# Lower per-expert slot limit for the mixture-of-experts dispatch, with the remaining tokens served by the overflow passes

A Trainium2 kernel in raw Bass, reviewed for correctness before it was run.

## The reference

~~~python
import math
import jax, jax.numpy as jnp
from jax import lax
import numpy as np
D_MODEL = 1024
BATCH = 1
SEQ = 256
DEPTH = 1
ATTN_HEADS = 8
HEAD_DIM = 64
ATTN_WIDTH = ATTN_HEADS * HEAD_DIM
Q_BLOCK = 128
POOL_WINDOWS = (2, 4, 8, 16)
POOL_GROUPS = len(POOL_WINDOWS)
POOL_WIDTH = D_MODEL - ATTN_WIDTH
POOL_GROUP_DIM = POOL_WIDTH // POOL_GROUPS
IN_WIDTH = 3 * ATTN_WIDTH + ATTN_HEADS + POOL_WIDTH
N_EXPERT_GROUPS = 4
EXPERTS_PER_GROUP = 8
TOP_K_EXPERT = 2
D_EXPERT = 256
N_MOD = 6
EPS = 1e-6
NEG_INF = -1e30
FGATE_BIAS_INIT = 3.0
def rmsnorm(x, g):
    xf = x.astype(jnp.float32)
    y = xf * lax.rsqrt(jnp.mean(xf * xf, axis=-1, keepdims=True) + EPS)
    return (y * g.astype(jnp.float32)).astype(x.dtype)
def modulate(h, shift, scale):
    return h * (1.0 + scale[:, None, :]) + shift[:, None, :]
def forgetting_attention(q, k, v, log_f):
    B, S, H, dh = q.shape
    nb = S // Q_BLOCK
    qh = q.transpose(0, 2, 1, 3)
    kh = k.transpose(0, 2, 1, 3)
    vh = v.transpose(0, 2, 1, 3)
    F = jnp.cumsum(log_f, axis=1).transpose(0, 2, 1)
    q_blocks = qh.reshape(B, H, nb, Q_BLOCK, dh).transpose(2, 0, 1, 3, 4)
    fq_blocks = F.reshape(B, H, nb, Q_BLOCK).transpose(2, 0, 1, 3)
    starts = jnp.arange(nb, dtype=jnp.int32) * Q_BLOCK
    key_pos = jnp.arange(S, dtype=jnp.int32)
    scale = 1.0 / math.sqrt(dh)
    def one_block(args):
        qb, fqb, start = args
        s = jnp.einsum('bhqd,bhkd->bhqk', qb, kh).astype(jnp.float32) * scale
        s = s + fqb[..., None] - F[:, :, None, :]
        qpos = start + jnp.arange(Q_BLOCK, dtype=jnp.int32)
        causal = key_pos[None, :] <= qpos[:, None]
        s = jnp.where(causal[None, None], s, NEG_INF)
        p = jax.nn.softmax(s, axis=-1).astype(vh.dtype)
        return jnp.einsum('bhqk,bhkd->bhqd', p, vh)
    out = lax.map(one_block, (q_blocks, fq_blocks, starts))
    return out.transpose(1, 0, 3, 2, 4).reshape(B, S, H * dh)
def trailing_mean(cs, w):
    S = cs.shape[1]
    prev = jnp.pad(cs[:, :S - w], ((0, 0), (w, 0), (0, 0)))
    cnt = jnp.minimum(jnp.arange(1, S + 1), w).astype(jnp.float32)
    return (cs - prev) / cnt[None, :, None]
def multiscale_pool(u, w_pool, pool_scale):
    B, S, _ = u.shape
    ug = u.reshape(B, S, POOL_GROUPS, POOL_GROUP_DIM)
    cs = jnp.cumsum(ug.astype(jnp.float32), axis=1)
    pooled = jnp.stack(
        [trailing_mean(cs[:, :, g, :], w) for g, w in enumerate(POOL_WINDOWS)], axis=2)
    diff = (pooled - ug.astype(jnp.float32)).astype(u.dtype)
    mixed = jnp.einsum('bsgc,gcd->bsgd', diff, w_pool)
    return mixed.reshape(B, S, POOL_WIDTH) * pool_scale
def hierarchical_moe(h, w_rg, b_rg, w_re, b_re, w_gate, w_up, w_down):
    lg = jnp.matmul(h, w_rg).astype(jnp.float32) + b_rg
    pg = jax.nn.softmax(lg, axis=-1)
    top_p, top_g = lax.top_k(pg, 1)
    le = jnp.einsum('td,gde->tge', h, w_re).astype(jnp.float32) + b_re
    le_sel = jnp.take_along_axis(le, top_g[:, :, None], axis=1)[:, 0]
    ev, ei = lax.top_k(le_sel, TOP_K_EXPERT)
    ew = jax.nn.softmax(ev, axis=-1)
    e_comb = jnp.sum(jax.nn.one_hot(ei, EXPERTS_PER_GROUP, dtype=jnp.float32) * ew[..., None], axis=1)
    g_comb = jax.nn.one_hot(top_g[:, 0], N_EXPERT_GROUPS, dtype=jnp.float32) * top_p
    comb = (g_comb[:, :, None] * e_comb[:, None, :]).astype(h.dtype)
    y = jnp.zeros_like(h)
    for g in range(N_EXPERT_GROUPS):
        a = jnp.einsum('td,edf->tef', h, w_gate[g])
        b = jnp.einsum('td,edf->tef', h, w_up[g])
        act = jax.nn.silu(a) * b * comb[:, g, :, None]
        y = y + jnp.einsum('tef,efd->td', act, w_down[g])
    return y
def first_inputs(seed: int = 0) -> dict:
    key = jax.random.key(seed)
    ks = jax.random.split(key, 20)
    f32 = jnp.float32
    D, L = D_MODEL, DEPTH
    G, E, F = N_EXPERT_GROUPS, EXPERTS_PER_GROUP, D_EXPERT
    def nrm(k, shape, scale):
        return jax.random.normal(k, shape, f32) * scale
    return {
        "x": nrm(ks[0], (BATCH, SEQ, D), 1.0),
        "c": nrm(ks[1], (BATCH, D), 1.0),
        "norm_mix_g": 1.0 + nrm(ks[2], (L, D), 0.02),
        "norm_ffn_g": 1.0 + nrm(ks[3], (L, D), 0.02),
        "norm_final_g": 1.0 + nrm(ks[4], (D,), 0.02),
        "w_ada": nrm(ks[5], (L, D, N_MOD * D), 0.5 * D ** -0.5),
        "b_ada": nrm(ks[6], (L, N_MOD * D), 0.02),
        "w_in": nrm(ks[7], (L, D, IN_WIDTH), D ** -0.5),
        "b_fgate": FGATE_BIAS_INIT + nrm(ks[8], (L, ATTN_HEADS), 0.1),
        "w_pool": nrm(ks[9], (L, POOL_GROUPS, POOL_GROUP_DIM, POOL_GROUP_DIM), POOL_GROUP_DIM ** -0.5),
        "pool_scale": 1.0 + nrm(ks[10], (L, POOL_WIDTH), 0.1),
        "w_out": nrm(ks[11], (L, D, D), D ** -0.5),
        "w_router_group": nrm(ks[12], (L, D, G), D ** -0.5),
        "b_router_group": nrm(ks[13], (L, G), 0.01),
        "w_router_expert": nrm(ks[14], (L, G, D, E), D ** -0.5),
        "b_router_expert": nrm(ks[15], (L, G, E), 0.01),
        "w_expert_gate": nrm(ks[16], (L, G, E, D, F), D ** -0.5),
        "w_expert_up": nrm(ks[17], (L, G, E, D, F), D ** -0.5),
        "w_expert_down": nrm(ks[18], (L, G, E, F, D), F ** -0.5),
    }
def first_block(x, c, norm_mix_g, norm_ffn_g, norm_final_g, w_ada, b_ada, w_in, b_fgate,
              w_pool, pool_scale, w_out, w_router_group, b_router_group, w_router_expert,
              b_router_expert, w_expert_gate, w_expert_up, w_expert_down):
    B, S, D = x.shape
    split_pts = [ATTN_WIDTH, 2 * ATTN_WIDTH, 3 * ATTN_WIDTH, 3 * ATTN_WIDTH + ATTN_HEADS]
    c_act = jax.nn.silu(c)
    for l in range(DEPTH):
        mod = jnp.matmul(c_act, w_ada[l]) + b_ada[l]
        sh_m, sc_m, gt_m, sh_f, sc_f, gt_f = jnp.split(mod, N_MOD, axis=-1)
        h = modulate(rmsnorm(x, norm_mix_g[l]), sh_m, sc_m)
        proj = jnp.matmul(h, w_in[l])
        q, k, v, f_logit, u = jnp.split(proj, split_pts, axis=-1)
        q = q.reshape(B, S, ATTN_HEADS, HEAD_DIM)
        k = k.reshape(B, S, ATTN_HEADS, HEAD_DIM)
        v = v.reshape(B, S, ATTN_HEADS, HEAD_DIM)
        log_f = jax.nn.log_sigmoid(f_logit.astype(jnp.float32) + b_fgate[l].astype(jnp.float32))
        attn_out = forgetting_attention(q, k, v, log_f)
        pool_out = multiscale_pool(u, w_pool[l], pool_scale[l])
        mix = jnp.matmul(jnp.concatenate([attn_out, pool_out.astype(attn_out.dtype)], axis=-1), w_out[l])
        x = x + gt_m[:, None, :] * mix
        h = modulate(rmsnorm(x, norm_ffn_g[l]), sh_f, sc_f)
        ffn = hierarchical_moe(h.reshape(B * S, D), w_router_group[l], b_router_group[l],
                               w_router_expert[l], b_router_expert[l], w_expert_gate[l],
                               w_expert_up[l], w_expert_down[l])
        x = x + gt_f[:, None, :] * ffn.reshape(B, S, D)
    return rmsnorm(x, norm_final_g)
CHUNK = 64
SB_HEADS = 8
SB_HEAD_DIM = 64
SB_WIDTH = SB_HEADS * SB_HEAD_DIM
HG_HEADS = 4
HG_HEAD_DIM = 128
HG_WIDTH = HG_HEADS * HG_HEAD_DIM
N_BRANCH = 2
D_FF = 4 * D_MODEL
IN_COLS = 3 * SB_WIDTH + 4 * HG_WIDTH + N_BRANCH * D_MODEL
def rmsnorm_2(x, g):
    xf = x.astype(jnp.float32)
    y = xf * lax.rsqrt(jnp.mean(xf * xf, axis=-1, keepdims=True) + EPS)
    return y * g.astype(jnp.float32)
def split_heads(t, n_heads):
    b, s, w = t.shape
    return t.reshape(b, s, n_heads, w // n_heads).transpose(0, 2, 1, 3)
def merge_heads(t):
    b, h, s, d = t.shape
    return t.transpose(0, 2, 1, 3).reshape(b, s, h * d)
def stick_breaking_attention(q, k, v):
    b, h, s, dh = q.shape
    nb = s // Q_BLOCK
    scale = dh ** -0.5
    qb = q.reshape(b, h, nb, Q_BLOCK, dh).transpose(2, 0, 1, 3, 4)
    kpos = jnp.arange(s)
    def block(args):
        qi, i = args
        qpos = i * Q_BLOCK + jnp.arange(Q_BLOCK)
        z = jnp.einsum('bhqd,bhkd->bhqk', qi, k) * scale
        mask = kpos[None, :] < qpos[:, None]
        log_beta = jax.nn.log_sigmoid(z)
        log_rem = jnp.where(mask, log_beta - z, 0.0)
        between = lax.cumsum(log_rem, axis=3, reverse=True) - log_rem
        w = jnp.where(mask, jnp.exp(log_beta + between), 0.0)
        return jnp.einsum('bhqk,bhkd->bhqd', w, v)
    out = lax.map(block, (qb, jnp.arange(nb)))
    return out.transpose(1, 2, 0, 3, 4).reshape(b, h, s, dh)
def hgrn2_chunkwise(q, k, v, log_f):
    b, h, s, dk = q.shape
    dv = v.shape[-1]
    nc = s // CHUNK
    def to_chunks(t):
        return t.reshape(b, h, nc, CHUNK, t.shape[-1]).transpose(2, 0, 1, 3, 4)
    qc, kc, vc, gc = to_chunks(q), to_chunks(k), to_chunks(v), to_chunks(log_f)
    causal = jnp.arange(CHUNK)[:, None] >= jnp.arange(CHUNK)[None, :]
    def step(state, inp):
        qi, ki, vi, gi = inp
        bcum = jnp.cumsum(gi, axis=2)
        diff = bcum[:, :, :, None, :] - bcum[:, :, None, :, :]
        decay = jnp.exp(jnp.where(causal[:, :, None], diff, -jnp.inf))
        scores = jnp.einsum('bhtd,bhsd,bhtsd->bhts', qi, ki, decay)
        o = jnp.einsum('bhts,bhse->bhte', scores, vi) \
            + jnp.einsum('bhtd,bhde->bhte', qi * jnp.exp(bcum), state)
        b_last = bcum[:, :, -1:, :]
        k_dec = ki * jnp.exp(b_last - bcum)
        state = jnp.exp(b_last[:, :, 0, :])[..., None] * state \
            + jnp.einsum('bhsd,bhse->bhde', k_dec, vi)
        return state, o
    s0 = jnp.zeros((b, h, dk, dv), jnp.float32)
    _, o = lax.scan(step, s0, (qc, kc, vc, gc))
    return o.transpose(1, 2, 0, 3, 4).reshape(b, h, s, dv)
def hybrid_layer(x, layer, norm1_g, w_in, b_gate, lb_logits, hg_norm_g, w_o_sb, w_o_hg, w_out,
                 norm2_g, w_ff1, w_ff2):
    f32 = jnp.float32
    xn = rmsnorm_2(x, norm1_g[layer])
    u = xn @ w_in[layer].astype(f32)
    c = np.cumsum([SB_WIDTH, SB_WIDTH, SB_WIDTH, HG_WIDTH, HG_WIDTH, HG_WIDTH, HG_WIDTH, D_MODEL])
    q_sb, k_sb, v_sb, f_raw, i_hg, q_hg, g_hg, gate_sb, gate_hg = jnp.split(u, list(c), axis=-1)
    o_sb = stick_breaking_attention(split_heads(q_sb, SB_HEADS), split_heads(k_sb, SB_HEADS),
                                    split_heads(v_sb, SB_HEADS))
    o_sb = merge_heads(o_sb)
    lb_all = jnp.cumsum(jax.nn.softmax(lb_logits.astype(f32), axis=0), axis=0)
    lb = lb_all[layer]
    sig = jax.nn.sigmoid(f_raw)
    f = lb + (1.0 - lb) * sig
    log_f = jnp.log(f)
    k_hg = (1.0 - lb) * jax.nn.sigmoid(-f_raw)
    o_hg = hgrn2_chunkwise(split_heads(jax.nn.silu(q_hg), HG_HEADS), split_heads(k_hg, HG_HEADS),
                           split_heads(i_hg, HG_HEADS), split_heads(log_f, HG_HEADS))
    o_hg = rmsnorm_2(o_hg, hg_norm_g[layer].reshape(HG_HEADS, 1, HG_HEAD_DIM))
    o_hg = merge_heads(o_hg) * jax.nn.silu(g_hg)
    bg = b_gate[layer].astype(f32)
    g_a = jax.nn.sigmoid(gate_sb + bg[:D_MODEL])
    g_b = jax.nn.sigmoid(gate_hg + bg[D_MODEL:])
    merged = g_a * (o_sb @ w_o_sb[layer].astype(f32)) + g_b * (o_hg @ w_o_hg[layer].astype(f32))
    h = x.astype(f32) + merged @ w_out[layer].astype(f32)
    hn = rmsnorm_2(h, norm2_g[layer])
    a = jnp.square(jax.nn.relu(hn @ w_ff1[layer].astype(f32)))
    h = h + a @ w_ff2[layer].astype(f32)
    return h
def second_inputs(seed: int = 0) -> dict:
    key = jax.random.key(seed)
    ks = jax.random.split(key, 14)
    f32 = jnp.float32
    def nrm(k, shape, fan_in):
        return jax.random.normal(k, shape, f32) * (fan_in ** -0.5)
    return {
        "x": jax.random.normal(ks[0], (BATCH, SEQ, D_MODEL), f32),
        "norm1_g": 1.0 + 0.05 * jax.random.normal(ks[1], (DEPTH, D_MODEL), f32),
        "w_in": nrm(ks[2], (DEPTH, D_MODEL, IN_COLS), D_MODEL),
        "b_gate": 0.05 * jax.random.normal(ks[3], (DEPTH, N_BRANCH * D_MODEL), f32),
        "lb_logits": 0.5 * jax.random.normal(ks[4], (DEPTH + 1, HG_WIDTH), f32),
        "hg_norm_g": 1.0 + 0.05 * jax.random.normal(ks[5], (DEPTH, HG_WIDTH), f32),
        "w_o_sb": nrm(ks[6], (DEPTH, SB_WIDTH, D_MODEL), SB_WIDTH),
        "w_o_hg": nrm(ks[7], (DEPTH, HG_WIDTH, D_MODEL), HG_WIDTH),
        "w_out": nrm(ks[8], (DEPTH, D_MODEL, D_MODEL), D_MODEL),
        "norm2_g": 1.0 + 0.05 * jax.random.normal(ks[9], (DEPTH, D_MODEL), f32),
        "w_ff1": nrm(ks[10], (DEPTH, D_MODEL, D_FF), D_MODEL),
        "w_ff2": nrm(ks[11], (DEPTH, D_FF, D_MODEL), D_FF),
        "final_g": 1.0 + 0.05 * jax.random.normal(ks[12], (D_MODEL,), f32),
    }
def second_block(x, norm1_g, w_in, b_gate, lb_logits, hg_norm_g, w_o_sb, w_o_hg, w_out,
              norm2_g, w_ff1, w_ff2, final_g):
    h = x.astype(jnp.float32)
    for layer in range(DEPTH):
        h = hybrid_layer(h, layer, norm1_g, w_in, b_gate, lb_logits, hg_norm_g, w_o_sb, w_o_hg,
                         w_out, norm2_g, w_ff1, w_ff2)
    return rmsnorm_2(h, final_g).astype(x.dtype)
def setup_inputs(seed=0):
    out = dict(first_inputs(seed))
    for name, value in second_inputs(seed + 1).items():
        if name != "x":
            out[name + "_2"] = value
    return out
def reference(
    x, c, norm_mix_g, norm_ffn_g, norm_final_g, w_ada, b_ada, w_in, b_fgate, w_pool, pool_scale,
    w_out, w_router_group, b_router_group, w_router_expert, b_router_expert, w_expert_gate,
    w_expert_up, w_expert_down, norm1_g_2, w_in_2, b_gate_2, lb_logits_2, hg_norm_g_2, w_o_sb_2,
    w_o_hg_2, w_out_2, norm2_g_2, w_ff1_2, w_ff2_2, final_g_2,
):
    x = first_block(
        x, c, norm_mix_g, norm_ffn_g, norm_final_g, w_ada, b_ada, w_in, b_fgate, w_pool,
        pool_scale, w_out, w_router_group, b_router_group, w_router_expert, b_router_expert,
        w_expert_gate, w_expert_up, w_expert_down,
    )
    return second_block(
        x, norm1_g_2, w_in_2, b_gate_2, lb_logits_2, hg_norm_g_2, w_o_sb_2, w_o_hg_2, w_out_2,
        norm2_g_2, w_ff1_2, w_ff2_2, final_g_2,
    )
_drawn_inputs = setup_inputs
def setup_inputs(seed=0):
    import zlib
    import numpy as np
    out = dict(_drawn_inputs(seed))
    spreads = {}
    factors = {'norm_mix_g': 6.121,
     'norm_ffn_g': 4.22,
     'b_fgate': 47.405,
     'b_router_group': 8.0,
     'b_router_expert': 8.0,
     'b_gate_2': 6.14,
     'lb_logits_2': 3.237,
     'hg_norm_g_2': 3.585}
    for name, (base, spread) in spreads.items():
        noise = np.random.default_rng([zlib.crc32(name.encode()), seed]).standard_normal(out[name].shape)
        drawn = base * np.exp(spread * noise) if base else spread * noise
        out[name] = __import__('jax').numpy.asarray(drawn.astype(out[name].dtype))
    for name, factor in factors.items():
        out[name] = (out[name] * factor).astype(out[name].dtype)
    return out
~~~

## The kernel before

This version passed the check below.

Parts that the change does not touch are left out, as marked.

~~~python
import concourse.bass as bass
from concourse import mybir
from contextlib import ExitStack
import numpy as np
D = 1024
NE = 32
CAP = 64
LIM = 64
PASSES = 256 // LIM
NR = 5
NS = 4
CONSTS = [("ident", 128), ("su", 128), ("ui", 128), ("ones", 128), ("neg", 256), ("negst", 128),
          ("iota1", 64), ("desc", 8), ("eid", 32), ("maskA", 8), ("eps", 1), ("hgm", 1024),
          ("reset", 256), ("st01", 128)]
NCONST = sum(n for _, n in CONSTS)
def const_table():
    p = np.arange(128)[:, None]
    f = np.arange(128)[None, :]
    t = {}
    t["ident"] = (p == f)
    t["su"] = (p < f)
    t["ui"] = -1.0 * (p >= f)
    t["ones"] = np.ones((128, 128))
    t["neg"] = np.concatenate([np.zeros((128, 128)), np.where(f <= p, 0.0, -1e30)], 1)
    t["negst"] = np.where(p < f, 0.0, -1e30)
    t["st01"] = (p < f)
    t["iota1"] = np.broadcast_to(np.where(np.arange(64) < LIM, np.arange(1, 65), -1), (128, 64))
    t["desc"] = np.broadcast_to(np.arange(8, 0, -1), (128, 8))
    t["eid"] = np.broadcast_to(np.arange(32) * CAP, (128, 32))
    t["maskA"] = (p % 8 == np.arange(8)[None, :]) & (p < 16)
    t["eps"] = np.full((128, 1), 1e-6)
    m = [p == f]
    for l in range(7):
        h = 1 << l
        m.append((p // (2 * h) == f // (2 * h)) & (p % (2 * h) < h) & (f % (2 * h) >= h))
    t["hgm"] = np.concatenate(m, 1)
    t["reset"] = np.broadcast_to((np.arange(256) % 64 != 0), (128, 256))
    return np.ascontiguousarray(np.concatenate([np.asarray(t[n], np.float32) for n, _ in CONSTS], 1))
def band_table():
    s = np.arange(256)[:, None]
    t = np.arange(256)[None, :]
    out = []
    for w in (2, 4, 8, 16):
        cnt = np.minimum(t + 1, w)
        b = np.where((s <= t) & (s > t - w), 1.0 / cnt, 0.0) - (s == t)
        out.append(b.reshape(2, 128, 256).transpose(1, 0, 2).reshape(128, 512))
    return np.ascontiguousarray(np.concatenate(out, 1).astype(np.float32))
class Line:
    def __init__(self, name, sems):
        self.name, self.sems, self.ops, self.seen = name, sems, [], {}
        self.k, self.n = 0, 0
    def wait(self, *marks):
        for m in marks:
            if m is None:
                continue
            sem, v, key = m
            if self.seen.get(key, 0) < v:
                self.seen[key] = v
                self.ops.append(lambda e, sem=sem, v=v: e.wait_ge(sem, v))
    def run(self, fn, *after):
        self.wait(*after)
        self.ops.append(fn)
    def do(self, fn, *after):
        self.wait(*after)
        if self.n >= 2000:
            self.k, self.n = self.k + 1, 0
        self.n += 1
        sem = self.sems[self.k]
        self.ops.append(lambda e: fn(e).then_inc(sem, 1))
        return (sem, self.n, (self.name, self.k))
    def emit(self, e):
        for op in self.ops:
            op(e)
def build(nc, a, out):
    fp, fr, i32 = mybir.dt.float32, mybir.dt.float32r, mybir.dt.int32
    ACT, ALU, AX = mybir.ActivationFunctionType, mybir.AluOpType, mybir.AxisListType
    root = ExitStack()
    with root:
        def tensors(ctx):
            return lambda name, shape, dt=fp: ctx.enter_context(nc.sbuf_tensor(name, shape, dt))
        def sem(name):
            return root.enter_context(nc.semaphore(name))
        sb = tensors(root)
        PE, A, V, G, S = (Line(n, [sem(f"s_{n}{i}") for i in range(3)]) for n in ("pe", "act", "dve", "pool", "sp"))
        ps = [root.enter_context(nc.psum_tensor(f"ps{i}", [128, 512], fp)) for i in range(8)]
        ydram = nc.dram_tensor("y_scratch", [NE * CAP, D], fp, kind="Internal").ap()
        class Banks:
            def __init__(self, ids, marks=None):
                self.ids, self.k = ids, 0
                self.free = {i: (marks or {}).get(i) for i in ids}
            def take(self):
                i = self.ids[self.k % len(self.ids)]
                self.k += 1
                assert self.free[i] != "held"
                PE.wait(self.free[i])
                self.free[i] = "held"
                return i
        raw = [sb(f"raw{i}", [128, 2048]) for i in range(NR)]
        whi = [sb(f"whi{i}", [128, 2048], fr) for i in range(NS)]
        wlo = [sb(f"wlo{i}", [128, 2048], fr) for i in range(NS)]
        cst = sb("cst", [128, NCONST])
        C, at = {}, 0
        for name, n in CONSTS:
            C[name] = cst[:, at:at + n]
            at += n
        X = sb("X", [128, 2, 1024])
        GT = sb("GT", [128, 2048])
        GTM, GTF = GT[:, 0:1024], GT[:, 1024:2048]
        XH = sb("XH", [128, 8, 256], fr)
        XL = sb("XL", [128, 8, 256], fr)
        XT = sb("XT", [128, 8, 256])
        cc = sb("cc", [128, 8])
        ce = sb("ce", [128, 8])
        cact = sb("cact", [128, 8])
        gcol = sb("gcol", [128, 4, 8])
        badc = sb("badc", [128, 48])
        mcol = sb("mcol", [128, 4, 8])
        acol = sb("acol", [128, 2, 8])
        ss = sb("ss", [128, 2])
        rs = sb("rs", [128, 2])
        bfg = sb("bfg", [128, 8])
        wf = sb("wf", [128, 8, 8])
        psc = sb("psc", [128, 4])
        flag = sb("flag", [1, 1], i32)
        idx = sb("idx", [128, 2, 2], i32)
        wgt = sb("wgt", [128, 2, 2])
        print('persistent', nc.sbuf_base)
        n_small = [0]
        def load(dst, src, *after):
            s = sem(f"s_ld{n_small[0]}")
            n_small[0] += 1
            S.run(lambda e: e.dma_start(dst, src).then_inc(s, 16), *after)
            return (s, 16, ("ld", n_small[0]))
        pieces = []
        s_raw = [sem(f"s_raw{i}") for i in range(NR)]
        def half(w, cb, kb):
            return w[:, 4 * kb:4 * kb + 4, 512 * cb:512 * cb + 512]
        w_in, w_out = a["w_in_t"], a["w_out_t"]
        for b in range(4):
            pieces += [("ada", a["w_ada"], b, k) for k in range(2)]
        for b in range(4):
            pieces += [("w", w_in, b, k) for k in range(2)]
        for b in (4, 5):
            pieces += [("ada", a["w_ada"], b, k) for k in range(2)]
        for b in range(2):
            pieces += [("w", w_out, b, k) for k in range(2)]
        for b in range(6, 12):
            pieces += [("ada", a["w_ada"], b, k) for k in range(2)]
        for e in range(NE + 1):
            if e < NE:
                pieces += [("exp", a["w_exp"], e, k) for k in range(2)]
            if e:
                pieces += [("exp", a["w_exp"], e - 1, 2)]
        W2ORDER = [3, 5, 4, 6, 0, 1, 2, 7, 8, 9, 10]
        for b in W2ORDER:
            pieces += [("w", a["w_in_2"], b, k) for k in range(2)]
        for b in range(2):
            pieces += [("w", a["w_o_sb_2"], b, 0), ("w", a["w_o_hg_2"], b, 0)]
        for b in range(2):
            pieces += [("w", a["w_out_2"], b, k) for k in range(2)]
        for j in range(9):
            if j < 8:
                pieces += [("w", a["w_ff1_2"], j, k) for k in range(2)]
            if j:
                pieces += [("w", a["w_ff2_2"], b, j - 1) for b in range(2)]
        landed = {}
        pe_done = {}
        split_no = {}
        split_mark = {}
        st = {"next": 0, "split": 0, "read": 0}
        def load_piece(i, after):
            if i >= len(pieces):
                return
            kind, w, b, k = pieces[i]
            if kind == "exp":
                src = w[b, :, 2048 * k:2048 * k + 2048]
                dst = raw[i % NR][:, :]
            else:
                src = half(w, b, k)
                dst = raw[i % NR][:, :].rearrange("p (c n) -> p c n", c=4)
            s = s_raw[i % NR]
            S.run(lambda e: e.dma_start(dst, src).then_inc(s, 16), after)
            landed[i] = (s, 16 * (i // NR + 1), ("raw", i % NR))
        acc_free = [None, None, None]
        acc = []
        ada = {}
        def consume():
            i = st["next"]
            if i >= len(pieces):
                return False
            kind, w, b, k = pieces[i]
            r = raw[i % NR]
            if kind == "ada":
                dst = acc[b % 3]
                m = None
                for c in range(4):
                    cc_ = cact[:, 4 * k + c:4 * k + c + 1]
                    src = r[:, 512 * c:512 * c + 512]
                    if k == 0 and c == 0:
                        m = V.do(lambda e, d=dst, s_=src, c_=cc_: e.tensor_scalar(d[:, :], s_, c_, None, ALU.mult),
                                 landed[i], ada["cact"], acc_free[b % 3])
                    else:
                        m = V.do(lambda e, d=dst, s_=src, c_=cc_: e.scalar_tensor_tensor(
                            out=d[:, :], in0=s_, scalar=c_, in1=d[:, :], op0=ALU.mult, op1=ALU.add),
                            landed[i], m or ada[b])
                ada[b] = m
                st["next"] += 1
                load_piece(i + NR, m)
# ... lines 209 to 346 left out
        FF = t1("FF", [128, 2, 32])
        TA = t1("TA", [16, 256])
        TB = t1("TB", [16, 256])
        mxs = t1("mxs", [128, 8, 2])
        sms = t1("sms", [128, 8, 2])
        TM = XT[0:16, :, :]
# ... lines 353 to 533 left out
        XNH = t2("XNH", [128, 2, 1024], fr)
        XNL = t2("XNL", [128, 2, 1024], fr)
        RL = t2("RL", [128, 2, 36])
# ... lines 537 to 540 left out
        OH = [t2(f"OH{i}", [128, 2, 32]) for i in range(2)]
        MK = t2("MK", [128, 2, 32])
        RK = t2("RK", [128, 2, 32])
        CN = t2("CN", [128, 32])
# ... lines 545 to 547 left out
        GH = [XH, t2("GH", [128, 8, 256], fr)]
        GL = [XL, t2("GL", [128, 8, 256], fr)]
        SS = [t2(f"SS{i}", [128, 2, 256], fr) for i in range(2)]
# ... lines 551 to 555 left out
        WR = t2("WR", [128, 8, 36])
        RB = t2("RB", [128, 36])
# ... lines 558 to 565 left out
        AF, BF = acol[:, 1, :], mcol[:, 2, :]
# ... lines 567 to 627 left out
        v(lambda e: e.tensor_reduce(flagf[:, :], CN[:, :], AX.X, ALU.max))
        mflag = v(lambda e: e.tensor_scalar(flag[0:1, 0:1], flagf[0:1, :], float(LIM), None, ALU.is_gt))
        ss_free = [None, None]
        def pick(g):
# ... lines 632 to 736 left out
        for i in range(2):
            v(lambda e, i=i: e.tensor_tensor(big[:, :, :], RK[:, :, :], OH[i][:, :, :], ALU.mult))
            v(lambda e: e.tensor_reduce(r2[3][:, :], big[:, :, :], AX.X, ALU.add))
            v(lambda e, i=i: e.tensor_scalar(inside[i], r2[3][:, :], float(LIM), None, ALU.is_lt))
            v(lambda e: e.tensor_scalar(r2[3][:, :], r2[3][:, :], LIM - 1.0, None, ALU.min))
            v(lambda e, i=i: e.tensor_tensor(big[:, :, :], OH[i][:, :, :], row2(C["eid"]), ALU.mult))
            v(lambda e: e.tensor_reduce(r2[5][:, :], big[:, :, :], AX.X, ALU.add))
# ... lines 744 to 772 left out
        XW = t2("XW", [128, 6144])
        XS = t2("XS", [128, 2, 64], fr)
# ... lines 775 to 785 left out
        XO = {}
# ... lines 787 to 801 left out
        for ps_ in range(1, min(PASSES, 4)):
            before = (mo_,) if mo_ else ()
            m = xv.do(lambda e, o=-float(LIM * ps_): e.tensor_scalar(M1[:, :, 0:1], MK[:, :, 0:1], o, None, ALU.add), *before)
            for t in range(2):
                m1 = xv.do(lambda e, t=t: e.tensor_scalar(XS[:, t, :], C["iota1"], M1[:, t, 0:1], None, ALU.is_equal), m)
# ... lines 807 to 893 left out
        Y = gates[:, :, :].rearrange("p a b -> p (a b)").rearrange("p (k t d) -> p k t d", k=2, t=2)
        xn2 = ta("xn2", [128, 2, 1024])
        GF = ta("hgk", [128, 4, 256])
# ... lines 897 to 917 left out
        GFB = GF[:, :, :].rearrange("p a b -> p (a b)")
# ... lines 919 to 944 left out
        E = XT
# ... lines 946 to 1022 left out
        def hg_prep(hd):
# ... lines 1024 to 1037 left out
            T = [bc[:, c, 63:64] for c in range(4)]
# ... lines 1039 to 1179 left out
        NON = ta("NON", [128, 128])
# ... lines 1181 to 1200 left out
        MH = tensors(p3)("MH", [128, 8, 256], fr)
        ML = tensors(p3)("ML", [128, 8, 256], fr)
# ... lines 1203 to 1237 left out
        FH = [t4(f"FH{i}", [128, 4, 256], fr) for i in range(2)]
        FL = [t4(f"FL{i}", [128, 4, 256], fr) for i in range(2)]
        FGB = t4("FGB", [128, 1024])
# ... lines 1241 to 1306 left out
def kernel(**inputs):
# ... lines 1308 to 1355 left out
    for name, v in data.items():
        v = _np.ascontiguousarray(v)
        arrays[f"in_{name}"] = v
        args[name] = nc.dram_tensor(f"in_{name}", v.shape, _mybir.dt.from_np(v.dtype), kind="ExternalInput").ap()
    out = nc.dram_tensor("out_0", (1, 256, 1024), _mybir.dt.float32, kind="ExternalOutput").ap()
# ... lines 1361 to 1364 left out
~~~

## The change

The change lowers the number of tokens an expert takes in its main pass from 64 to 16, while each expert keeps a stride of 64 rows in the scratch tensor. Slots past the limit are marked in the `iota1` constant so that no token selects them. Tokens of higher rank get weight zero in the main gather. The flag-controlled overflow passes serve them instead, each covering the next 16 ranks, so four passes reach 64 tokens per expert.

~~~diff
--- before.py
+++ after.py
@@ -4,9 +4,9 @@
 import numpy as np
 D = 1024
 NE = 32
 CAP = 64
-LIM = 64
+LIM = 16
 PASSES = 256 // LIM
 NR = 5
 NS = 4
 CONSTS = [("ident", 128), ("su", 128), ("ui", 128), ("ones", 128), ("neg", 256), ("negst", 128),
~~~

## The check

The check is the build for the chip, then a run in the instruction-level simulator with its race detector on. The run must end, and the outputs must be finite and agree with the reference within bounds. The ways it can end:

A. it passes
B. a data race: two accesses to the same memory (SBUF, PSUM or DRAM) that nothing orders, a PSUM bank conflict among them
C. a semaphore race: a wait that different increments can meet, or an increment or clear that is not ordered with a wait and can change what the wait sees
D. deadlock or hang: instructions wait on each other for ever, whether the build finds the cycle, the simulator stops, or the run times out
E. NaN or inf turns up in an output or on the way
F. wrong values: finite, but they differ from the reference by more than the check allows
G. a read of memory that was never written or still holds another tile's data, or an access out of bounds
H. the build refuses the kernel: no space, an operand or instruction that the hardware rules do not allow, or a check of the builder such as low-precision accumulation
I. the chip stops the program with an error

## The review, before the run

**What the constant reaches.** In the visible code `LIM` sets `PASSES`, the `iota1` table, the overflow flag, the `inside` mask, the rank clamp and the offset of each overflow pass. No visible tile shape depends on it, so SBUF space should not change. The unrolled trip count is also unchanged: `range(1, min(PASSES, 4))` gives passes 1, 2 and 3 for both `PASSES` = 4 and `PASSES` = 16.

**Is the overflow path now taken?** Yes, almost certainly. 256 tokens choose two experts each, which is 512 assignments over 32 experts, a mean of exactly 16. `ALU.is_gt` against 16 is false only if every expert has exactly 16. With the limit at 64 the path was very probably skipped, so the earlier pass says little about it.

**Is the capacity sufficient?** The main pass and three overflow passes cover 64 ranks. The routing logits vary mostly by token; the common shift and the biases are small beside that. A maximum near 30 is plausible, so dropping `PASSES` from 16 to 4 should lose nothing on this data.

**Main pass.**
- `MK` appears to be rank + 1 for routed tokens and 0 for the others, to match the one-based `iota1`. It is never negative, so sentinel −1 matches nothing and slots 16 to 63 gather zeros.
- The clamp `LIM - 1.0` gives rows 0 to 15 of the expert, inside its 64-row stride.
- `inside` is `rank < 16`, which should zero the weight of later tokens. Safe.

**Overflow passes: the place that deserves the least trust.** Each pass computes `MK[:, :, 0:1]` plus `-float(LIM * ps_)` into `M1`, then `XS` = (`C["iota1"]` == `M1`). The table is `np.where(np.arange(64) < LIM, np.arange(1, 65), -1)`. At 64 it held no −1. At 16, columns 16 to 63 all hold −1, and `M1` can now be negative.
- Pass 1: a token with `MK` = 15 gives 15 − 16 = −1 and equals the sentinel in all 48 columns.
- Pass 2: `MK` = 31 does the same. Pass 3: `MK` = 47 does the same.
- Unrouted tokens give −16, −32 and −48, which match nothing. Ranks 16 to 31 give 1 to 16 in pass 1, as intended.

Every expert with at least 15 tokens, probably more than half of them, therefore has one token already served in the main pass selected 48 more times in pass 1. `XS` is written at its full width of 64, and no visible line trims it to `LIM`. If the return to token order uses the same selection matrix, that token gains about 48 extra copies of its weighted expert output. The values stay finite, but perhaps twenty rows go badly wrong, and second-block attention spreads the error. Only a separate mask in the omitted combine, such as one on positive `M1`, would save it.

**Ordering.** The visible overflow chain orders `M1` before `XS` through mark `m`, and each pass after the last through `mo_`. Reuse of `XW`, `XS` and PSUM banks and the semaphores around the branch lie in omitted lines. The path runs for the first time here, so a race, a semaphore fault or a hang remains possible.

**Uninitialised reads.** Empty slots come from a zero selection rather than from unwritten memory. The full 64 columns of `XS` are written for both values of `t`. Nothing visible points to a NaN.

**Numerics.** Selection entries are 0 or 1, and the integers compared are exact in fp32. The comparison itself is exact, which is why the sentinel match is certain rather than marginal.

Chances: A 0.21, B 0.10, C 0.04, D 0.05, E 0.02, F 0.53, G 0.03, H 0.01, I 0.01.

Forecast: F.

## The result

The version gave wrong values.

~~~text
output 0 (1, 256, 1024): relative error 3.140e-01 (under 2e-2 is asked for); farthest at (0, 95, 622): -2.623183250427246 for 2.958860397338867
~~~

## The repair

A later version passed the same check. Against the failing version:

~~~diff
--- before.py
+++ after.py
@@ -18,19 +18,19 @@
     f = np.arange(128)[None, :]
     t = {}
     t["ident"] = (p == f)
     t["su"] = (p < f)
     t["ui"] = -1.0 * (p >= f)
     t["ones"] = np.ones((128, 128))
     t["neg"] = np.concatenate([np.zeros((128, 128)), np.where(f <= p, 0.0, -1e30)], 1)
     t["negst"] = np.where(p < f, 0.0, -1e30)
     t["st01"] = (p < f)
-    t["iota1"] = np.broadcast_to(np.where(np.arange(64) < LIM, np.arange(1, 65), -1), (128, 64))
+    t["iota1"] = np.broadcast_to(np.where(np.arange(64) < LIM, np.arange(1, 65), -1000), (128, 64))
     t["desc"] = np.broadcast_to(np.arange(8, 0, -1), (128, 8))
     t["eid"] = np.broadcast_to(np.arange(32) * CAP, (128, 32))
     t["maskA"] = (p % 8 == np.arange(8)[None, :]) & (p < 16)
     t["eps"] = np.full((128, 1), 1e-6)
     m = [p == f]
     for l in range(7):
         h = 1 << l
         m.append((p // (2 * h) == f // (2 * h)) & (p % (2 * h) < h) & (f % (2 * h) >= h))
     t["hgm"] = np.concatenate(m, 1)
~~~

## Why

The fault is the filler value in the selection table. The table line is `np.where(np.arange(64) < LIM, np.arange(1, 65), -1)`. With `LIM = 64` the condition holds in all 64 columns, so the table held no −1 at all. With `LIM = 16`, columns 16 to 63 hold −1, which is 48 columns.

The −1 is meant to match no token. The overflow loop compares the table with a shifted number. It forms `M1` from `MK[:, :, 0:1]` and `o=-float(LIM * ps_)`, then writes `XS` with `C["iota1"], M1[:, t, 0:1], None, ALU.is_equal`. The shift can turn a positive rank number into −1.

`MK` is computed in lines left out. The one-based table and the shift fit rank + 1 for a routed token and 0 otherwise. On that reading:

- Pass 1 subtracts 16. `MK` = 15 becomes −1 and matches 48 columns. `MK` = 17 to 32 becomes 1 to 16, as intended.
- Pass 2 subtracts 32, so `MK` = 31 becomes −1.
- Pass 3 subtracts 48, so `MK` = 47 becomes −1.

The token that collides was served already, in the main pass for 15 and in the preceding pass for 31 and 47. It is then selected again into every column that should be empty.

512 assignments over 32 experts average exactly 16. On an uneven routing some expert exceeds 16, and the flag test `float(LIM), None, ALU.is_gt` then calls for these passes. With an average of 16, at least one expert holds 15 or more tokens; the printed runs do not count how many do. The extra selections are finite, so the run ends and only the comparison objects: relative error 3.140e-01 where under 2e-2 is asked.

The repair changes one number, −1 to −1000, and that version passed the same check. It is a cure. The smallest `M1` in the three passes is 0 − 48 = −48 on the reading above, so −1000 cannot be met. Columns 16 to 63 of `XS` are then zero for every token in these passes. The other lines in the repair hunk are context.

The passing run also shows that on this input nothing else in the change pushes the result past the bound. That includes the cap `min(PASSES, 4)`, which the kernel already had and which now stops at 64 ranks although `PASSES` rises from 4 to 16, the clamp at `LIM - 1.0`, and the reuse of buffers in the overflow passes.

The evidence does not settle how the extra columns of `XS` reached the output. The lines that use it after the comparison are left out, so the number of extra contributions per token is unknown. It also does not settle how many tokens collided, in which passes, or whether (0, 95, 622) belongs to one of them. Second-block attention can carry an error to later rows.

## On a chip

Yes, wrong values from the same cause would be expected on a chip, with no error raised, because the fault lies in a host-built table and an exact comparison, not in timing. This rests on the code and on the Trainium skill's page "VectorE: DVE Perf Modes", which says that the Vector engine computes in fp32 and is exact for integers below 2^24. It takes `xv`, whose definition is left out, to issue to that engine. No chip run is shown.

## The review in hindsight

The review was right in both letter and cause. The deciding step was to evaluate the table at the new limit and put the shifted value beside it: "At 64 it held no −1. At 16, columns 16 to 63 all hold −1, and `M1` can now be negative." It then worked out 15 − 16, 31 − 32 and 47 − 48.

It also declined to count the earlier pass in favour of the overflow path, since the limit of 64 probably never took that path and certainly never put the filler in the table.

Its estimates of the damage, "about 48 extra copies" and "perhaps twenty rows", rest on a combine step in lines left out. No run confirms either. The main-pass remark that sentinel −1 matches nothing was properly limited to the unshifted `MK`, and the main argument holds. Two wordings are loose. The change raises `PASSES` from 4 to 16, and the cap at 4 was there before. `M1` could be negative at 64 too, but then the table held no −1 to meet it.

## What to carry to other kernels

A filler value in a compare table that is meant to match nothing must differ from every value it is compared with, after all shifts and in every pass. When a constant changes, evaluate each table built from it at the new value, and look for branches of a `where` that were empty before. A pass at the old value says nothing about those entries. Work out the least and greatest compared value in each trip and check that the filler lies below the least or above the greatest of them all.
